# A change to a kernel

A Trainium2 kernel in raw Bass. Each change is traced through the code before it is run; then its result is given, and at the end why.

## The inputs

From the reference program:

~~~python
D_MODEL = 1024
BATCH = 1
SEQ = 1024
DEPTH = 1
DEC_BATCH = 1
DEC_SEQ = 64
PAST_LEN = 1024
CHUNK = 64
Q_BLOCK = 128
MIX_WIDTH = D_MODEL // 2
H_A = 4
DV_A = MIX_WIDTH // H_A
DK_A = DV_A // 2
QK_A = H_A * DK_A
GATE_RANK = 16
GATE_TAU = 16.0
H_B = 8
DH_B = MIX_WIDTH // H_B
N_BRANCH = 2
N_GROUPS = 4
EXPERTS_PER_GROUP = 8
N_EXPERTS = N_GROUPS * EXPERTS_PER_GROUP
TOP_K = 2
D_EXPERT = D_MODEL // 2
MOE_BLOCK = 128
RMS_EPS = 1e-6
SPLIT_POINTS = (QK_A, 2 * QK_A, 2 * QK_A + MIX_WIDTH, 2 * QK_A + 2 * MIX_WIDTH,
                2 * QK_A + 2 * MIX_WIDTH + GATE_RANK, 2 * QK_A + 3 * MIX_WIDTH + GATE_RANK,
                2 * QK_A + 4 * MIX_WIDTH + GATE_RANK, 2 * QK_A + 5 * MIX_WIDTH + GATE_RANK)
IN_WIDTH = 2 * QK_A + 5 * MIX_WIDTH + GATE_RANK + N_BRANCH * D_MODEL
kernel_name = 'gla_stickbreak_hmoe_stream_step'
_drawn_inputs = setup_inputs
def setup_inputs(seed: int = 0) -> dict:
    key = jax.random.key(seed)
    ks = jax.random.split(key, 24)
    f32 = jnp.float32
    def nrm(k, shape, scale):
        return jax.random.normal(k, shape, f32) * scale
    return {
        'x_prompt': nrm(ks[0], (BATCH, SEQ, D_MODEL), 1.0),
        'x_sample': nrm(ks[1], (DEC_BATCH, DEC_SEQ, D_MODEL), 1.0),
        'state_gla': nrm(ks[2], (DEPTH, DEC_BATCH, H_A, DK_A, DV_A), 0.5),
        'cache_sb_k': nrm(ks[3], (DEPTH, DEC_BATCH, PAST_LEN, H_B, DH_B), 1.0),
        'cache_sb_v': nrm(ks[4], (DEPTH, DEC_BATCH, PAST_LEN, H_B, DH_B), 1.0),
        'norm_mix_gain': 1.0 + nrm(ks[5], (DEPTH, D_MODEL), 0.02),
        'w_in': nrm(ks[6], (DEPTH, D_MODEL, IN_WIDTH), D_MODEL ** -0.5),
        'w_gla_gate_up': nrm(ks[7], (DEPTH, GATE_RANK, QK_A), GATE_RANK ** -0.5),
        'b_gla_gate': nrm(ks[8], (DEPTH, QK_A), 0.02),
        'gla_norm_gain': 1.0 + nrm(ks[9], (DEPTH, DV_A), 0.02),
        'w_branch': nrm(ks[10], (DEPTH, N_BRANCH, MIX_WIDTH, D_MODEL), MIX_WIDTH ** -0.5),
        'w_out': nrm(ks[11], (DEPTH, D_MODEL, D_MODEL), D_MODEL ** -0.5),
        'norm_ffn_gain': 1.0 + nrm(ks[12], (DEPTH, D_MODEL), 0.02),
        'w_router_group': nrm(ks[13], (DEPTH, D_MODEL, N_GROUPS), D_MODEL ** -0.5),
        'b_router_group': nrm(ks[14], (DEPTH, N_GROUPS), 0.01),
        'w_router_expert': nrm(ks[15], (DEPTH, D_MODEL, N_EXPERTS), D_MODEL ** -0.5),
        'b_router_expert': nrm(ks[16], (DEPTH, N_EXPERTS), 0.01),
        'w_exp_gate': nrm(ks[17], (DEPTH, N_EXPERTS, D_MODEL, D_EXPERT), D_MODEL ** -0.5),
        'w_exp_up': nrm(ks[18], (DEPTH, N_EXPERTS, D_MODEL, D_EXPERT), D_MODEL ** -0.5),
        'w_exp_down': nrm(ks[19], (DEPTH, N_EXPERTS, D_EXPERT, D_MODEL), D_EXPERT ** -0.5),
        'norm_final_gain': 1.0 + nrm(ks[20], (D_MODEL,), 0.02),
    }
def setup_inputs(seed=0):
    import zlib
    import numpy as np
    out = dict(_drawn_inputs(seed))
    spreads = {}
    factors = {'b_gla_gate': 6.45,
     'b_router_group': 4.42,
     'b_router_expert': 3.395,
     'norm_final_gain': 25.504,
     'gla_norm_gain': 3.158,
     'cache_sb_k': 2.791}
    for name, (base, spread) in spreads.items():
        noise = np.random.default_rng([zlib.crc32(name.encode()), seed]).standard_normal(out[name].shape)
        drawn = base * np.exp(spread * noise) if base else spread * noise
        out[name] = __import__('jax').numpy.asarray(drawn.astype(out[name].dtype))
    for name, factor in factors.items():
        out[name] = (out[name] * factor).astype(out[name].dtype)
    return out
~~~

## The kernel

This version passes the check below. Parts that the changes do not touch are left out, as marked.

~~~python
from contextlib import ExitStack
import numpy as np
import concourse.bass as bass
from concourse import mybir
P = 128
D = 1024
SEQ, DEC, PAST = 1024, 64, 1024
TILES = (SEQ + DEC + P - 1) // P
PROMPT_TILES = SEQ // P
ROWS = TILES * P
SAMPLE = TILES - 1
KD = D // P
MIX = D // 2
H_A, DV = 4, 128
DK = 64
# ... lines 16 to 20 left out
GROUPS, PER_GROUP, EXPERTS = 4, 8, 32
ROUTES = GROUPS + EXPERTS
FF = D // 2
EPS = 1e-6
N = 512
# ... lines 26 to 30 left out
ASSIGNED = 2 * (SEQ + DEC)
BLOCKS = EXPERTS + ASSIGNED // P
# ... lines 33 to 38 left out
I32 = mybir.dt.int32
# ... lines 40 to 53 left out
    def __init__(self, engine, sem, start=0):
        self.engine, self.sem, self.start, self.count = engine, sem, start, 0
# ... lines 56 to 68 left out
def constants_pool(pool, s, iota, tri, made, done):
# ... lines 70 to 84 left out
    for where, op, fill, base, step, mult in selects:
        pool.affine_select(out=where, in_=where, compare_op=op, fill=fill, base=base, pattern=[[step, P]],
                           channel_multiplier=mult).then_inc(done, 1)
    pool.iota(iota[:, 0:EXPERTS], pattern=[[1, EXPERTS]], base=0, channel_multiplier=0).then_inc(done, 1)
    pool.iota(iota[:, EXPERTS:], pattern=[[1, GROUPS]], base=0, channel_multiplier=0).then_inc(done, 1)
    pool.iota(s.assignment[:], pattern=[[P, TILES], [0, 2]], base=0, channel_multiplier=1).then_inc(done, 1)
def constants_vector(dve, s, iota, tri, done, cast):
    dve.wait_ge(done, 9)
# ... lines 93 to 98 left out
    dve.tensor_scalar(s.tri_mid[0:64, :], tri[0:64, :], -1 / GATE_TAU, None, ALU.add).then_inc(cast, 1)
    dve.tensor_copy(s.tri_mid[64:P, :], tri[64:P, :]).then_inc(cast, 1)
def mix_in(nc, s, io):
    SLICES, STAGES, BANKS = 12, 3, 2
# ... lines 103 to 220 left out
        at = ended["prep", m]
# ... lines 222 to 225 left out
        at = ended["z", u]
# ... lines 227 to 231 left out
        before = (pair - 1) * UNITS_PAIR
# ... lines 233 to 241 left out
        at = ended["gate", b]
# ... lines 243 to 248 left out
        before = ended["mix", t - 1] if t else ended["ends",] + 4.0
# ... lines 250 to 259 left out
    with ExitStack() as ctx:
        sb = lambda name, shape, dt=F32: ctx.enter_context(nc.sbuf_tensor(name, shape, dt))
        sem = semaphores(nc, ctx)
# ... lines 263 to 312 left out
        p_bank = ctx.enter_context(nc.psum_tensor("p_bank", [P, BANKS, N], F32))
# ... lines 314 to 401 left out
        def _(sp):
# ... lines 403 to 426 left out
            for _, kind, *what in sp_steps:
# ... lines 428 to 438 left out
                else:
# ... lines 440 to 478 left out
                    elif kind == "state_out":
                        (t,) = what
                        j, out = (1, io["gla_sample"]) if t == SAMPLE else (0, io["gla_prompt"])
                        rows = out.rearrange("a b h k v -> (a b h) k v")
                        sp.wait_ge(stated, t + 1)
                        for g in range(G):
                            for v in range(2):
                                sp.dma_start(rows[2 * g + v], state[v * DK:(v + 1) * DK, j, g]).then_inc(state_out, 16)
# ... lines 487 to 497 left out
        def slice_high(act, n):
            act.wait_ge(w_loaded[n % SLICES], 16 * (n // SLICES + 1))
            cols = slice_columns(n)
            act.activation(w_hi[:, n % SLICES, cols], w_raw[:, n % SLICES, cols], ACT.Copy).then_inc(w_high, 1)
        def ht_high_part(act, t):
            act.wait_ge(x_turned, t + 1)
            n = DEC if t == SAMPLE else P
            act.activation(ht_hi[:, :, t * P:t * P + n], turned_x[t % 2][:, :, 0:n], ACT.Copy).then_inc(ht_high, 1)
        @block.scalar
        def _(act):
# ... lines 508 to 528 left out
            for _, kind, *what in act_steps:
# ... lines 530 to 546 left out
                elif kind == "prep_high":
# ... lines 548 to 550 left out
                    act.activation(qk_hi[:, first * P:(first + n) * P], t_bank[:, prep_turn[m] % 2, 0:n * P],
                                   ACT.Copy).then_inc(qk_high, 1)
# ... lines 553 to 575 left out
                elif kind == "turned":
# ... lines 577 to 583 left out
                    for v in range(2):
                        rows = slice(v * DK, (v + 1) * DK)
                        act.activation(turned_q[rows, t % 2, v], blocks[rows, 0:G], ACT.Copy).then_inc(turned_out, 1)
                    act.activation(turned_k[:, t % 2], blocks[:, G:2 * G], ACT.Copy).then_inc(turned_out, 1)
# ... lines 588 to 599 left out
                else:
                    pair, part = what
                    act.wait_ge(attended, 2 * (pair * UNITS_PAIR + (UNITS_PAIR - 1 if part else FULL)) + 2)
                    if part == 0:
                        if pair:
                            act.wait_ge(o_stored, 16 * pair)
                        act.activation(o_nat[:, 0:PROMPT_TILES].rearrange("p t (h d) -> p h t d", d=DH),
                                       o_bank[:].rearrange("p h (t d) -> p h t d", d=DH), ACT.Copy).then_inc(o_moved, 1)
                    else:
                        act.activation(o_nat[:, SAMPLE].rearrange("p (h d) -> p h d", d=DH), o_bank[:, :, 0:DH],
                                       ACT.Copy).then_inc(o_moved, 1)
        def evacuate(dve, g):
            dve.wait_ge(product, g + 1)
            pos, t = groups[g]
            if ORDER[pos] == RANKS:
                if t == 2:
# ... lines 616 to 619 left out
                    dve.tensor_tensor(out, p_bank[0:RANK, g % BANKS, 0:DEC], out, ALU.add).then_inc(evacuated, 1)
# ... lines 621 to 627 left out
            if t == SAMPLE:
# ... lines 629 to 631 left out
                dve.tensor_tensor(out, p_bank[0:DEC, g % BANKS], out, ALU.add).then_inc(evacuated, 1)
# ... lines 633 to 643 left out
        def _(dve):
# ... lines 645 to 673 left out
            for _, kind, *what in dve_steps:
# ... lines 675 to 696 left out
                elif kind == "bias":
# ... lines 698 to 701 left out
                    dve.tensor_tensor(gate[:, at:at + width], gate_bank(b)[:, 0:width],
                                      bias[:].rearrange("p a n -> p (a n)")[:, 0:width], ALU.add).then_inc(biased, 1)
# ... lines 704 to 758 left out
                elif kind == "reduce":
                    (t,) = what
                    dve.wait_ge(squared_o, t + 1)
                    dve.tensor_reduce(stat_o[:, 0, t], square_o[:].rearrange("p (h v) -> p h v", v=DV), X,
                                      ALU.add).then_inc(summed_sq, 1)
                elif kind == "rescale":
# ... lines 765 to 768 left out
                    dve.tensor_tensor(normed_o[:].rearrange("p (h v) -> p h v", v=DV),
                                      o_bank[:, t % 2].rearrange("p (h v) -> p h v", v=DV),
                                      stat_o[:, 2, t].unsqueeze(2).to_broadcast([P, H_A, DV]), ALU.mult).then_inc(scaled_o, 1)
# ... lines 772 to 780 left out
        def _(pool):
# ... lines 782 to 791 left out
            for _, kind, *what in pool_steps:
# ... lines 793 to 806 left out
                elif kind == "root":
                    (t,) = what
                    pool.wait_ge(summed_sq, t + 1)
                    pool.tensor_scalar(stat_o[:, 1, t], stat_o[:, 0, t], 1.0 / DV, EPS, ALU.mult, ALU.add).then_inc(rooted_o, 1)
# ... lines 811 to 828 left out
        def turn(pe, t):
# ... lines 830 to 835 left out
        def multiply(pe, g, k):
# ... lines 837 to 846 left out
            if ORDER[pos] == RANKS and t == 2:
                out, rows = p_bank[:, g % BANKS, 0:P], rows_of(SAMPLE)
                pe.matmul(out, w_hi[:, j, 0:P], ht_hi[:, k, rows], start=(k == 0), stop=False)
                last = pe.matmul(out, w_lo[:, j, 0:P], ht_hi[:, k, rows], start=False, stop=(k == KD - 1))
            elif t == SAMPLE:
                out, rows = p_bank[:, g % BANKS], rows_of(SAMPLE)
                pe.matmul(out, ht_hi[:, k, rows], w_hi[:, j], start=(k == 0), stop=False)
                last = pe.matmul(out, ht_hi[:, k, rows], w_lo[:, j], start=False, stop=(k == KD - 1))
            elif ORDER[pos] == RANKS:
                width = width_of(g)
                out, rows = p_bank[:, g % BANKS, 0:width], slice(t * N, t * N + width)
# ... lines 858 to 860 left out
            else:
                out, rows = p_bank[:, g % BANKS], rows_of(t)
# ... lines 863 to 1029 left out
def merge(nc, s, io, sb, sem, banks, link):
# ... lines 1031 to 1054 left out
    both, both_last = sb("both", [P, EXPERTS], BF16), sb("both_last", [P, EXPERTS], BF16)
# ... lines 1056 to 1069 left out
    turn = banks[:, 4:6].rearrange("p b (k c) -> p (b k) c", c=P)
# ... lines 1071 to 1091 left out
    def load_tile(sp, t, kind, sample=False):
        if kind == "o":
            sp.dma_start(o_nat[:], io["mixed"][bass.ds(t * P, P), :]).then_inc(o_in, 16)
        elif kind == "gates":
            sp.dma_start(gates[:], io["projected"][bass.ds(t * P, P), COL_GATES:MAIN]).then_inc(gates_in, 16)
        else:
            src = io["x_rows"] if sample else io["x_prompt"]
            sp.dma_start(x_t[:], src[bass.ds(t * P, P), :]).then_inc(x_in, 16)
    def feed(sp, t, gates_next=True, o_after=True, output=True, x_next="prompt"):
# ... lines 1101 to 1106 left out
        if output:
            sp.wait_ge(x_done, t)
            sp.dma_start(io["x_mid"][bass.ds((t - 1) * P, P), :], x_new[:]).then_inc(x_stored, 16)
# ... lines 1110 to 1112 left out
            sp.dma_start(io["h_mid"][bass.ds((t - 1) * P, P), :], h_new[:]).then_inc(h_stored, 16)
# ... lines 1114 to 1127 left out
        feed(sp, 0, output=False)
# ... lines 1129 to 1134 left out
        feed(sp, SAMPLE, gates_next=False, o_after=False, x_next="sample")
        feed(sp, SAMPLE + 1, gates_next=False, o_after=False, x_next=None)
    def first_branch(pe, which):
        for k in range(which * KD // 2, (which + 1) * KD // 2):
            first, final = k % 4 == 0, k % 4 == 3
            pe.wait_ge(w_split, k + 1)
            for n in range(D // N):
                cols = slice(n * N, (n + 1) * N)
# ... lines 1143 to 1146 left out
    def branch(pe, which):
        for n in range(D // N):
            cols = slice(n * N, (n + 1) * N)
# ... lines 1150 to 1155 left out
    def turned(pe, source):
        for k in range(KD):
            last = pe.transpose(turn[:, k], source[:, k * P:(k + 1) * P], s.ident[:])
        return last
    def output_half(pe, n):
        cols = slice(n * N, (n + 1) * N)
# ... lines 1162 to 1246 left out
    def h_evac(act, t):
        act.wait_ge(h_turned_s, t + 1)
        act.activation(h_turned[:], turn[:], ACT.Copy).then_inc(h_out, 1)
    def odds_of(t):
        return (odds_last, pair_last) if isinstance(t, int) and t == SAMPLE else (odds, pair)
    def chance(act, t):
        act.wait_ge(hot_done, t + 1)
        odds, pair = odds_of(t)
        rel = s.group_rel[:, bass.ds(t, 1)].rearrange("p a g -> p (a g)")
        act.activation(odds[:, 0], rel, ACT.Sigmoid).then_inc(chances, 1)
        act.activation(odds[:, 1], rel, ACT.Sigmoid, scale=-1.0).then_inc(chances, 1)
        act.activation(pair[:, 0:1], s.gap[:, bass.ds(t, 1)], ACT.Sigmoid).then_inc(chances, 1)
        act.activation(pair[:, 1:2], s.gap[:, bass.ds(t, 1)], ACT.Sigmoid, scale=-1.0).then_inc(chances, 1)
    def step_act(act, t, branches=True, o_next=True, output=True, routes=True):
        if routes:
            h_evac(act, t - 2)
        if o_next:
            act.wait_ge(o_turned, t + 2)
            act.activation(o_hi[:], turn[:], ACT.Copy).then_inc(o_high, 1)
            act.wait_ge(gates_in, t * 16 + 32)
            act.activation(gates[:], gates[:], ACT.Sigmoid).then_inc(opened, 1)
        if branches:
            act.wait_ge(m_turned, t + 1)
            act.activation(m_hi[:], turn[:], ACT.Copy).then_inc(m_high, 1)
# ... lines 1271 to 1276 left out
    def scalar(act):
# ... lines 1278 to 1280 left out
        for j in range(PIECES):
            if j == 1:
                act.wait_ge(o_turned, 1)
                act.activation(o_hi[:], turn[:], ACT.Copy).then_inc(o_high, 1)
            if j == KD:
# ... lines 1286 to 1288 left out
                act.activation(o_hi[:], turn[:], ACT.Copy).then_inc(o_high, 1)
            if j == KD + KD // 2:
                act.wait_ge(m_turned, 1)
                act.activation(m_hi[:], turn[:], ACT.Copy).then_inc(m_high, 1)
            act.wait_ge(w_loaded[j], 16)
            act.activation(w_hi[j // KD][:, j % KD], w_raw[j // KD][:, j % KD],
                           ACT.Copy).then_inc(w_high, 1)
# ... lines 1296 to 1312 left out
        act.activation(opened_early[:], s.ident[:, 0:1], ACT.Silu)
    def first_peak(dve, chain, values, width, top, number, iota):
        chain.link(dve.tensor_reduce(top, values, X, ALU.max))
        chain.link(dve.scalar_tensor_tensor(cand[:, 0:width], values, top, iota, ALU.is_lt, ALU.add))
        chain.link(dve.tensor_reduce(number, cand[:, 0:width], X, ALU.min))
    def choose(dve, t, base):
# ... lines 1319 to 1321 left out
        chain.mark(dve.tensor_scalar(s.group_rel[:, bass.ds(t, 1)].rearrange("p a g -> p (a g)"), logits[:, EXPERTS:],
                                     peak[:, 0:1], None, ALU.subtract))
        chain.link(dve.tensor_scalar(group_hot[:], iota_g, peak[:, 1:2], MASKED, ALU.not_equal, ALU.mult))
        chain.link(dve.tensor_tensor(open_l[:].rearrange("p (g e) -> p g e", e=PER_GROUP),
                                     logits[:, 0:EXPERTS].rearrange("p (g e) -> p g e", e=PER_GROUP),
                                     group_hot[:].unsqueeze(2).to_broadcast([P, GROUPS, PER_GROUP]), ALU.add))
        for j in range(2):
            number = s.number[:, bass.ds(t * 2 + j, 1)]
            first_peak(dve, chain, open_l[:], EXPERTS, peak[:, 2 + j:3 + j], number, iota_e)
            hot = hot_rows[:, bass.ds(t * 2 + j, 1)].rearrange("p a e -> p (a e)")
            chain.link(dve.tensor_scalar(hot, iota_e, number, None, ALU.is_equal))
            if j == 0:
                chain.link(dve.scalar_tensor_tensor(open_l[:], hot, 3 * MASKED, open_l[:], ALU.mult, ALU.add))
        chain.mark(dve.tensor_tensor(s.gap[:, bass.ds(t, 1)], peak[:, 2:3], peak[:, 3:4], ALU.subtract))
        hots = hot_rows[:, bass.ds(t * 2, 2)]
        chain.link(dve.tensor_scalar(hots, hots, s.valid[:, bass.ds(t, 1)], None, ALU.mult))
        dve.tensor_tensor(both_of(t)[:], hot_rows[:, bass.ds(t * 2, 1)].rearrange("p a e -> p (a e)"),
                          hot_rows[:, bass.ds(t * 2 + 1, 1)].rearrange("p a e -> p (a e)"), ALU.add).then_inc(hot_done, 1)
        return chain.count
    def assign(dve, t, base, counts=y[:, 1, 0:2 * EXPERTS]):
        chain = Chain(dve, place_chain, base)
        dve.wait_ge(counted, t + 1)
        chain.link(dve.tensor_tensor(place[:], counts[:, 0:EXPERTS], s.carry[:], ALU.add))
        dve.tensor_tensor(s.carry[:], s.carry[:], counts[:, EXPERTS:], ALU.add).then_inc(counts_read, 1)
        chain.link(dve.tensor_tensor(picked[:], hot_rows[:, bass.ds(t * 2, 2)],
                                     place[:].unsqueeze(1).to_broadcast([P, 2, EXPERTS]), ALU.mult))
        at = s.at[:, bass.ds(t * 2, 2)]
        chain.link(dve.tensor_reduce(at, picked[:], X, ALU.add))
        chain.mark(dve.tensor_scalar(slot_f[:, 0], at, float(P), float(NOWHERE), ALU.is_ge, ALU.mult))
        chain.link(dve.scalar_tensor_tensor(slot_f[:, 1], s.number[:, bass.ds(t * 2, 2)], 64.0 * P, at, ALU.mult,
                                            ALU.add))
        dve.scalar_tensor_tensor(slot[:, bass.ds(t, 1)].rearrange("p a k -> p (a k)"), slot_f[:, 0],
                                 s.nowhere[:, bass.ds(t, 1)], slot_f[:, 1], ALU.add, ALU.add).then_inc(slots_ready, 1)
        return chain.count
    ROUTE_LINKS, PLACE_LINKS = 17, 5
    def read_logits(dve, t, out=route_out):
        dve.wait_ge(routed, t + 1)
        dve.tensor_tensor(logits[:], out, b_route[:], ALU.add).then_inc(logits_read, 1)
    def mix(dve, t):
# ... lines 1361 to 1366 left out
        dve.tensor_tensor(m[:], m[:], m_b[:], ALU.add).then_inc(m_done, 1)
    def step_dve(dve, t, branches=True, o_next=True, output=True, routes=True):
# ... lines 1369 to 1374 left out
        if o_next:
            dve.wait_ge(o_high, t + 2)
            dve.tensor_tensor(o_lo[:], turn[:], o_hi[:].bitcast(F32), ALU.subtract).then_inc(o_low, 1)
        if output:
# ... lines 1379 to 1381 left out
            dve.tensor_tensor(x_new[:], out[:], x_t[:], ALU.add).then_inc(x_done, 1)
        if branches:
            dve.wait_ge(m_high, t + 1)
            dve.tensor_tensor(m_lo[:], turn[:], m_hi[:].bitcast(F32), ALU.subtract).then_inc(m_low, 1)
        if output:
            dve.wait_ge(squared, t)
            dve.tensor_scalar(stat[:, 1:2], stat[:, 0:1], 1.0 / D, EPS, ALU.mult, ALU.add).then_inc(meaned, 1)
# ... lines 1389 to 1395 left out
    def share(dve, t):
# ... lines 1397 to 1401 left out
        chain.link(dve.tensor_reduce(total[:], odds[:, 0], X, ALU.add))
        chain.link(dve.reciprocal(total[:], total[:]))
        dve.tensor_scalar(entry[:, bass.ds(t, 1), :, 1].rearrange("p a k -> p (a k)"), pair[:], total[:, 0:1], None,
                          ALU.mult).then_inc(share_set, 1)
        assert chain.count == SHARE_LINKS
    def late(dve):
# ... lines 1408 to 1411 left out
        chain.link(dve.tensor_scalar(blocks_i[:], s.carry[:], float(P - 1), None, ALU.add))
        chain.link(dve.tensor_scalar(blocks_i[:], blocks_i[:], 7, None, ALU.arith_shift_right))
        chain.link(dve.tensor_scalar(extra, blocks_i[:], -1.0, 0.0, ALU.add, ALU.max))
        chain.link(dve.memset(zero, 0.0))
        chain.link(dve.tensor_tensor_scan(upto, extra, zero, zero[:, 0:1], ALU.add, ALU.add))
        chain.link(dve.tensor_tensor(start, upto, extra, ALU.subtract))
        chain.link(dve.tensor_scalar(start, start, float(EXPERTS - 1), float(P), ALU.add, ALU.mult))
        chain.link(dve.tensor_tensor(late_pick, hot_rows[:], start.unsqueeze(1).to_broadcast([P, 2 * TILES, EXPERTS]),
                                     ALU.mult))
        pick = late_f[:].rearrange("p t k -> p (t k)")
        chain.link(dve.tensor_reduce(pick, late_pick, X, ALU.add))
        chain.link(dve.tensor_tensor(pick, pick, s.at[:], ALU.add))
        early = late_pick[:, 0, 0:2 * TILES]
        chain.link(dve.tensor_scalar(early, s.at[:], float(P), float(NOWHERE), ALU.is_lt, ALU.mult))
        chain.link(dve.tensor_tensor(late_slot[:].rearrange("p t k -> p (t k)"), pick, early, ALU.add))
        more = BLOCKS + 1 - EXPERTS
        chain.link(dve.tensor_tensor(behind, upto[0:1, :].unsqueeze(1).to_broadcast([1, more, EXPERTS]),
                                     s.iota[0:1, 0:more].unsqueeze(2).to_broadcast([1, more, EXPERTS]), ALU.is_le))
        chain.link(dve.tensor_reduce(owner_f[:, EXPERTS:], behind, X, ALU.add))
        chain.link(dve.tensor_scalar(owner_f[:, EXPERTS:], owner_f[:, EXPERTS:], float(EXPERTS - 1), None, ALU.min))
        chain.link(dve.tensor_copy(owner_f[:, 0:EXPERTS], s.iota[0:1, 0:EXPERTS]))
        chain.link(dve.tensor_copy(s.owner[:, 0:BLOCKS + 1], owner_f[:]))
        pairs = s.owner[:, BLOCKS + 1:BLOCKS + 2]
        chain.link(dve.tensor_scalar(pairs, upto[0:1, EXPERTS - 1:EXPERTS], 1.0, None, ALU.add))
        dve.tensor_scalar(pairs, pairs, 1, None, ALU.arith_shift_right).then_inc(late_ready, 1)
    def scatter(pool, slots, t, done):
        rows = DEC if t == SAMPLE else P
        for j in range(2):
            pool.indirect_dma_start(io["slot_table"], bass.IndirectOffsetOnAxis(ap=slots[0:rows, t, j:j + 1], axis=0),
                                    entry[0:rows, t, j], None, bounds_check=SLOTS - 1,
                                    oob_is_err=False).then_inc(done, 16)
    def vector(dve):
# ... lines 1444 to 1446 left out
        for j in range(PIECES):
            if j == 1:
                dve.wait_ge(o_high, 1)
                dve.tensor_tensor(o_lo[:], turn[:], o_hi[:].bitcast(F32), ALU.subtract).then_inc(o_low, 1)
            if j == KD:
                mix(dve, 0)
                dve.wait_ge(o_high, 2)
                dve.tensor_tensor(o_lo[:], turn[:], o_hi[:].bitcast(F32), ALU.subtract).then_inc(o_low, 1)
# ... lines 1455 to 1457 left out
            if j == KD + KD // 2:
                dve.wait_ge(m_high, 1)
                dve.tensor_tensor(m_lo[:], turn[:], m_hi[:].bitcast(F32), ALU.subtract).then_inc(m_low, 1)
# ... lines 1461 to 1468 left out
        dve.tensor_tensor(x_new[:], out[:], x_t[:], ALU.add).then_inc(x_done, 1)
        dve.wait_ge(squared, TILES)
        dve.tensor_scalar(stat[:, 1:2], stat[:, 0:1], 1.0 / D, EPS, ALU.mult, ALU.add).then_inc(meaned, 1)
# ... lines 1472 to 1501 left out
    def late_scatter(pool):
        pool.wait_ge(late_ready, 1)
        more = pool.value_load(s.owner[0:1, BLOCKS + 1:BLOCKS + 2])
# ... lines 1505 to 1514 left out
def experts(nc, s, io, sb, sem, banks, link):
# ... lines 1516 to 1518 left out
    LATER = BLOCKS + 1 - EXPERTS
# ... lines 1520 to 1523 left out
    x_nat = s.place(nc, "x_nat", [P, D], F32, 24 * N)[:]
    y_out = s.place(nc, "y_out", [P, D], F32, 24 * N + D)[:]
    x_second = s.place(nc, "x_second", [P, D], F32, 24 * N + 2 * D)[:]
    opened = s.place(nc, "opened", [P, FF], F32, 24 * N + 3 * D)
    hidden = s.place(nc, "hidden", [P, FF], F32, 24 * N + 3 * D + FF)
    x_hi = s.place(nc, "x_hi", [P, KD, P], F32R, 4 * KD * D + 8 * D)
    x_lo = s.place(nc, "x_lo", [P, KD, P], F32R, 4 * KD * D + 9 * D)
# ... lines 1531 to 1545 stand in the diff
        sem("later_in"), sem("later_turned"), sem("later_frame"), sem("later_share"))
    rows_zeroed = sem("rows_zeroed")
    loaded = (s.first_loaded, [sem(f"we_loaded_odd{j}") for j in range(6)])
    high = [sem(f"we_high{j}") for j in range(6)]
    split = [sem(f"we_split{j}") for j in range(6)]
    first_gathered, gathered, x_turned, x_high, x_low = sem("first_gathered"), sem("gathered"), sem("x_turned"), sem("x_high"), sem("x_low")
    gu_used, d_used = sem("gu_used"), sem("d_used")
    gate_open, a_done, a_turned, a_high, a_low = (sem("gate_open"), sem("a_done"), sem("a_turned"), sem("a_high"),
                                                  sem("a_low"))
    y_moved, y_scattered = sem("y_moved"), sem("y_scattered")
    gather_set, scatter_set = sem("gather_set"), sem("scatter_set")
    gather_begun, scatter_begun, rows_begun, slots_begun = sem("gather_begun"), sem("scatter_begun"), sem("rows_begun"), sem("slots_begun")
    def count_of(engine):
# ... lines 1559 to 1567 stand in the diff
    def load_gates(sp, b, odd, expert):
        for j in (G0, U0, G1, U1):
            sp.wait_ge(gu_used, b * 4 + (j - 3))
            load_piece(sp, j, odd, expert)
    def load_downs(sp, b, odd, expert):
# ... lines 1573 to 1575 left out
    def owner_of(sp, b):
        return sp.value_load(s.owner[0:1, bass.ds(b, 1)], min_val=0, max_val=EXPERTS - 1)
    def sync(sp):
        sp.wait_ge(link.out_done, TILES)
        sp.wait_ge(link.x_done, TILES)
        for j in (G0, U0, G1, U1):
# ... lines 1582 to 1589 stand in the diff
        load_gates(sp, 3, 1, 3)
        load_downs(sp, 2, 0, 2)
        end = count_of(sp)
        with sp.Fori(4, end, 2) as i:
            for b, odd in ((i, 0), (i + 1, 1)):
                load_gates(sp, b, odd, owner_of(sp, b))
                load_downs(sp, b - 1, 1 - odd, owner_of(sp, b - 1))
# ... lines 1597 to 1610 stand in the diff
        last.then_inc(x_turned, 1)
    def gate_up(pe, i, odd, rows_next=x_nat):
        pe.wait_ge(x_low, i + 1)
        pe.wait_ge(a_done, i)
        for j in (G0, U0, G1, U1):
            pe.wait_ge(split[j], i + 2)
            for kk in range(HALF):
                k = (j // 2) * HALF + kk
                cols = slice(kk * FF, (kk + 1) * FF)
# ... lines 1620 to 1626 left out
    def down(pe, i, odd, last_block=False):
# ... lines 1628 to 1630 left out
        for half, j in enumerate((G0, U0) if last_block else (D0, D1)):
            pe.wait_ge(split[j], i + (3 if last_block else 2))
            for kk in range(2):
                k = half * 2 + kk
                for n in range(2):
                    cols = slice(kk * D + n * N, kk * D + (n + 1) * N)
                    out = y[:, n * N:(n + 1) * N]
                    pe.matmul(out, a_hi[:, k], w_hi[:, j, cols], start=(k == 0), stop=False)
                    pe.matmul(out, a_hi[:, k], w_lo[odd][:, D0 + half, cols], start=False, stop=False)
                    last = pe.matmul(out, a_lo[:, k], w_hi[:, j, cols], start=False, stop=(k == FK - 1))
            last.then_inc(d_used, 1)
    def turn_hidden(pe, i):
        pe.wait_ge(a_done, i + 1)
        pe.wait_ge(a_low, i)
        for k in range(FK):
            last = pe.transpose(turn_a[:, k], hidden[:, k * P:(k + 1) * P], s.ident[:])
        last.then_inc(a_turned, 1)
    def tensor(pe):
# ... lines 1649 to 1657 stand in the diff
        gate_up(pe, 0, 0, x_second)
        turn_hidden(pe, 0)
        gate_up(pe, 1, 1)
        down(pe, 0, 0)
# ... lines 1662 to 1667 stand in the diff
            for b, odd in ((i, 0), (i + 1, 1)):
                gate_up(pe, b, odd)
                down(pe, b - 1, 1 - odd)
                turn_hidden(pe, b)
        gate_up(pe, end - 2, 0)
# ... lines 1673 to 1675 left out
        link.spread_rows(pe, banks[:, 7, 0:P])
        down(pe, end - 2, 0)
        turn_hidden(pe, end - 1)
        link.shared_rows(pe, y_out, turn_x)
        down(pe, end - 1, 1, last_block=True)
    def high_part(act, j, b, odd):
# ... lines 1682 to 1686 left out
        act.activation(w_hi[:, j], w_raw[odd][:, j], ACT.Copy).then_inc(high[j], 1)
    def last_high(act, j, slot, end):
        act.wait_ge(loaded[1][j], end * 8)
        act.wait_ge(gu_used, end * 4 + (slot + 1))
        act.activation(w_hi[:, slot], w_raw[1][:, j], ACT.Copy).then_inc(high[slot], 1)
    def first_high(act, j):
        act.wait_ge(s.first_loaded[j], 16)
        act.activation(w_hi[:, j], w_raw[0][:, j], ACT.Copy).then_inc(high[j], 1)
    def zero_rows(pool):
        pool.memset(x_nat, 0.0).then_inc(rows_zeroed, 1)
        pool.memset(x_second, 0.0).then_inc(rows_zeroed, 1)
        pool.wait_ge(rows_zeroed, 2)
    link.first_high, link.zero_rows = first_high, zero_rows
    link.x_second, link.x_nat, link.y_out = x_second, x_nat, y_out
    def rows_high(act, i):
        act.wait_ge(x_turned, i + 1)
        act.wait_ge(gu_used, i * 4 + 4)
        act.activation(x_hi[:], turn_x[:], ACT.Copy).then_inc(x_high, 1)
# ... lines 1705 to 1707 left out
        act.activation(opened[:], gu[:, 0], ACT.Silu).then_inc(gate_open, 1)
    def hidden_high(act, i):
        act.wait_ge(a_turned, i + 1)
        act.wait_ge(d_used, i * 2 + 2)
        act.activation(a_hi[:], turn_a[:], ACT.Copy).then_inc(a_high, 1)
# ... lines 1713 to 1719 stand in the diff
            hidden_high(act, i - 1)
            if y_before:
                move_y(act, i - 2, first_y)
            if first_down:
# ... lines 1724 to 1733 left out
            high_part(act, U1, i + 1, 1 - odd)
        if not before:
            first_high(act, D0)
        else:
# ... lines 1738 to 1757 stand in the diff
            for b, odd in ((i, 1), (i + 1, 0)):
                block_act(act, b, odd)
        move_y(act, end - 3)
        hidden_high(act, end - 2)
# ... lines 1762 to 1767 left out
        move_y(act, end - 2, done=link.prev_moved)
# ... lines 1769 to 1790 left out
    def block_dve(dve, i, odd, before=True, more=True):
# ... lines 1792 to 1802 left out
    def vector(dve):
# ... lines 1804 to 1811 left out
        block_dve(dve, 0, 0, before=False)
        link.late(dve)
        end = count_of(dve)
# ... lines 1815 to 1821 left out
        link.slot_lists(dve, frame[:, bass.ds(end - 2, 2)], share[:, bass.ds(end - 2, 2)])
        hide(dve, end - 1)
        low_part(dve, D1, end, 1, U0)
        link.match_slots(dve, banks[:, 7, 0:P])
# ... lines 1826 to 1834 left out
        for o in range(7, TILES):
            link.norm_rows(dve, o)
        link.norm_slots(dve, 0)
        link.norm_slots(dve, 1)
# ... lines 1839 to 1869 stand in the diff
        link.late_scatter(pool)
        pool.dma_start(later[:], io["slot_table"][EXPERTS * P:SLOTS, :].rearrange("(b p) a -> b p a", p=P)).then_inc(
            later_in, 16)
        set_gather(pool, 3)
        gather(pool, 3)
        pool.wait_ge(later_frame, 1)
        set_gather(pool, 4)
        end = count_of(pool)
# ... lines 1878 to 1881 left out
            set_gather(pool, i + 3)
        scatter_y(pool, end - 5)
        gather(pool, end - 1)
        set_scatter(pool, end - 4)
# ... lines 1886 to 1892 stand in the diff
    ORDER = (SAMPLE, *range(SAMPLE))
    rows = [link.x_second] + [s.place(nc, f"x_final{o}", [P, D], F32, (o - 1) * D)[:] for o in range(1, TILES)]
    x_slots, out_slots = [link.m_b[:], link.x_nat], [link.h_new[:], link.y_out]
    square, gain = link.m, link.gain
    stat = sb("stat_final", [P, 3, TILES + 2])
    at, at_prompt, at_sample = sb("slot_at", [P, 2], I32), sb("slot_at_prompt", [P, 2], I32), sb("slot_at_sample", [P, 2], I32)
    weight, number, only, shifted = (sb("slot_weight", [P, 2]), sb("slot_number", [P, 2]), sb("slot_only", [P, 2]),
                                     sb("slot_shifted", [P, 2]))
# ... lines 1901 to 1905 left out
    listed, list_chain, spread_turned = sem("slots_listed"), sem("slot_list_chain"), sem("spread_turned")
# ... lines 1907 to 1917 left out
    def load_rows(sp, orders):
        for o in orders:
            t, h = ORDER[o], height(o)
            sp.dma_start(rows[o][0:h], io["x_mid"][t * P:t * P + h, :]).then_inc(x_in[o], 16)
    def sync(sp):
        for o, t in enumerate(ORDER):
            sp.wait_ge(normed, o + 1)
            if t == SAMPLE:
                sp.dma_start(io["y_sample"][0], rows[o][0:DEC]).then_inc(sample_rows, 16)
            else:
                sp.dma_start(io["y_prompt"][0, t * P:(t + 1) * P, :], rows[o]).then_inc(prompt_rows, 16)
# ... lines 1929 to 1931 left out
    def square_of(act, order, x, column, h=P):
# ... lines 1933 to 1935 left out
        act.activation(stat[0:h, 1, column:column + 1], stat[0:h, 0, column:column + 1], ACT.Copy, bias=EPS).then_inc(meaned, 1)
    def square_rows(act, o):
        act.wait_ge(x_in[o], 16)
        square_of(act, SQUARES[o], rows[o][0:height(o)], o, height(o))
    def square_slots(act, w):
        act.wait_ge((prev_added, last_added)[w], 1)
        square_of(act, SQUARES[f"slots{w}"], x_slots[w], TILES + w)
    lists = Link()
    def slot_lists(dve, frames, shares):
        chain = lists.chain = Chain(dve, list_chain)
        dve.tensor_copy(weight[:], shares).then_inc(listed, 1)
        dve.tensor_copy(at[:], frames).then_inc(listed, 1)
        chain.link(dve.tensor_copy(number[:], frames))
        dve.tensor_copy(spread[:], number[:, 1:2].to_broadcast([P, P])).then_inc(listed, 1)
    def match_slots(dve, spread_t):
# ... lines 1951 to 1956 left out
        chain.link(dve.scalar_tensor_tensor(only[:, 0:1], twice[:], float(NOWHERE), number[:, 0:1], ALU.mult, ALU.add))
        dve.tensor_copy(at_prompt[:], only[:]).then_inc(placed, 1)
        chain.link(dve.tensor_scalar(shifted[:], only[:], float(SEQ), float(NOWHERE), ALU.is_lt, ALU.mult))
        chain.link(dve.tensor_tensor(shifted[:], shifted[:], only[:], ALU.add))
        dve.tensor_scalar(at_sample[:], shifted[:], float(SEQ), None, ALU.subtract).then_inc(placed, 1)
    def spread_rows(pe, spread_t):
        pe.wait_ge(listed, 3)
        pe.transpose(spread_t, spread[:], s.ident[:]).then_inc(spread_turned, 1)
# ... lines 1965 to 1971 left out
    def add_prev(dve):
        dve.wait_ge(slots_in[0], 16)
        dve.wait_ge(prev_moved, 1)
        dve.tensor_tensor(x_slots[0], x_slots[0], link.y_out, ALU.add).then_inc(prev_added, 1)
    def add_shared(dve, shared):
        dve.wait_ge(slots_in[1], 16)
        dve.wait_ge(shared_done, 1)
        dve.tensor_tensor(x_slots[1], x_slots[1], shared.rearrange("p k c -> p (k c)"), ALU.add).then_inc(shared_added, 1)
    def add_last(dve, y):
        dve.wait_ge(shared_added, 1)
        dve.scalar_tensor_tensor(x_slots[1], y[:], weight[:, 1:2], x_slots[1], ALU.mult, ALU.add).then_inc(last_added, 1)
    def norm_rows(dve, o):
        if o == 0:
            dve.wait_ge(gain_in, 16)
        h = slice(0, height(o))
        dve.wait_ge(rooted, SQUARES[o] + 1)
        dve.scalar_tensor_tensor(rows[o][h], rows[o][h], stat[h, 2, o:o + 1], gain[h], ALU.mult, ALU.mult).then_inc(normed, 1)
    def norm_slots(dve, w):
        column = TILES + w
        dve.wait_ge(rooted, SQUARES[f"slots{w}"] + 1)
# ... lines 1992 to 2001 left out
    def gpsimd(pool, last_frame, last_prompt, last_sample):
        def gather_slots(w):
            pool.indirect_dma_start(x_slots[w], None, io["x_mid"], bass.IndirectOffsetOnAxis(ap=at[:, w:w + 1], axis=0),
                                    bounds_check=last_frame, oob_is_err=False).then_inc(slots_in[w], 16)
        def store_slots(w, out, where, last):
            pool.indirect_dma_start(out, bass.IndirectOffsetOnAxis(ap=where[:, w:w + 1], axis=0), out_slots[w], None,
                                    bounds_check=last, oob_is_err=False).then_inc(slots_stored, 16)
        pool.wait_ge(listed, 3)
# ... lines 2010 to 2034 left out
def feed_forward(nc, s, io):
    with ExitStack() as ctx:
        sb = lambda name, shape, dt=F32: ctx.enter_context(nc.sbuf_tensor(name, shape, dt))
        sem = semaphores(nc, ctx)
# ... lines 2039 to 2041 left out
        banks = ctx.enter_context(nc.psum_tensor("banks_ffn", [P, 8, N], F32))
        link = Link()
        merge_sync, merge_tensor, merge_scalar, merge_vector, merge_gpsimd = merge(nc, s, io, sb, sem, banks, link)
        expert_sync, expert_tensor, expert_scalar, expert_vector, expert_gpsimd = experts(nc, s, io, sb, sem, banks, link)
# ... lines 2046 to 2071 left out
SCRATCH = {"projected": ((ROWS, MAIN), F32), "x_rows": ((ROWS, D), F32), "mixed": ((ROWS, D), F32),
           "x_mid": ((ROWS, D), F32), "h_mid": ((ROWS, D), F32), "slot_table": ((SLOTS, 2), F32)}
class Shared:
    def __init__(self, nc, ctx):
        sb = lambda name, shape, dt=F32: ctx.enter_context(nc.sbuf_tensor(name, shape, dt))
        self.ident, self.ident_b = sb("ident", [P, P]), sb("ident_b", [P, P], BF16)
# ... lines 2078 to 2083 left out
        self.assignment, self.rank_t = sb("assignment", [P, TILES, 2], I32), sb("rank_t", [RANK, ROWS])
        self.group_rel, self.gap = sb("group_rel", [P, TILES, GROUPS]), sb("gap", [P, TILES])
        self.number, self.at, self.carry = sb("number", [P, 2 * TILES]), sb("at", [P, 2 * TILES]), sb("carry", [P, EXPERTS])
        self.first_loaded = [ctx.enter_context(nc.semaphore(f"we_first_loaded{j}")) for j in range(6)]
        self.owner = sb("owner", [1, BLOCKS + 2], I32)
# ... lines 2089 to 2092 left out
    io = {**ins, **outs, **scratch}
# ... lines 2094 to 2103 left out
def laid_out(inputs):
# ... lines 2105 to 2107 left out
    w_main = np.concatenate([w_in[:, :lr], w_in[:, lr + RANK:]], axis=1)
    w_main = np.ascontiguousarray(w_main.reshape(D, CHUNKS, N).transpose(1, 0, 2)).reshape(CHUNKS * D, N)
    pieces = np.empty((EXPERTS, 6, P, 4 * N), np.float32)
    halves = pieces[:, 0:4].reshape(EXPERTS, 2, 2, P, 4, FF)
    for which, name in enumerate(("w_exp_gate", "w_exp_up")):
        halves[:, :, which] = a[name].reshape(EXPERTS, 2, 4, P, FF).transpose(0, 1, 3, 2, 4)
    pieces[:, 4:6] = a["w_exp_down"].reshape(EXPERTS, 2, 2, P, D).transpose(0, 1, 3, 2, 4).reshape(EXPERTS, 2, P, 2 * D)
    pieces = pieces.reshape(EXPERTS * 6 * P, 4 * N)
    return {
# ... lines 2117 to 2122 left out
        "w_router": np.concatenate([a["w_router_expert"][0], a["w_router_group"][0]], axis=1),
# ... lines 2124 to 2139 left out
~~~

## The check

Each version is built for the chip and then run in the instruction-level simulator with its race detector on. The run must end, and the outputs must be finite and agree with the reference within bounds. A version can fail by a data race, a semaphore race, a deadlock, NaN or inf, wrong values, a read of memory that it has not written, or a refusal by the build. The simulator fills memory that was never written with NaN and refuses most reads of bytes that still belong to an earlier tile.

## Change 1, to the kernel above

~~~diff
--- before.py
+++ after.py
@@ -1531,15 +1531,17 @@
     a_hi = s.place(nc, "a_hi", [P, FK, P], F32R, 4 * KD * D + 10 * D)
     a_lo = s.place(nc, "a_lo", [P, FK, P], F32R, 4 * KD * D + 10 * D + FF)
     table, later = sb("table", [EXPERTS, P, 2]), sb("later", [LATER, P, 2])
-    spread_table, slots_spread = sb("spread_table", [EXPERTS, 2, P]), sem("slots_spread")
     frame, share = sb("frame", [P, BLOCKS + 1], I32), sb("share", [P, BLOCKS + 1])
-    gather_at, scatter_at = sb("gather_at", [P, 1], I32), sb("scatter_at", [P, 1], I32)
+    half_frame = sb("half_frame", [P // 2, 2, BLOCKS + 1], I32)
+    gather_at, scatter_at = sb("gather_at", [P // 2, 2], I32), sb("scatter_at", [P // 2, 2], I32)
     gu = banks[:, 0:2]
     y = banks[:, 2:4].rearrange("p b n -> p (b n)")
     turn_x = banks[:, 4:6].rearrange("p b (k c) -> p (b k) c", c=P)
     turn_a = banks[:, 6].rearrange("p (k c) -> p k c", c=P)
     listed = banks[:, 7, 0:2 * EXPERTS].rearrange("p (a e) -> p a e", a=2)
     listed_later = banks[:, 7, 2 * EXPERTS:2 * EXPERTS + 2 * LATER].rearrange("p (a e) -> p a e", a=2)
+    halves = banks[0:P // 2, 7, P:P + 2 * EXPERTS].rearrange("p (a e) -> p a e", a=2)
+    halves_later = banks[0:P // 2, 7, 2 * P:2 * P + 2 * LATER].rearrange("p (a e) -> p a e", a=2)
     table_in, table_turned, frame_ready, share_ready = (
         sem("table_in"), sem("table_turned"), sem("frame_ready"), sem("share_ready"))
     later_in, later_turned, later_frame, later_share = (
@@ -1559,9 +1561,6 @@
         engine.wait_ge(link.late_ready, 1)
         pairs = engine.value_load(s.owner[0:1, BLOCKS + 1:BLOCKS + 2], min_val=0, max_val=(BLOCKS + 1 - EXPERTS) // 2)
         return pairs * 2 + EXPERTS
-    def spread_slots(act):
-        act.activation(spread_table[:].rearrange("b a (lane turn) -> b a lane turn", lane=16),
-                       table[:].rearrange("b (turn lane) a -> b a lane turn", lane=16), ACT.Copy).then_inc(slots_spread, 1)
     def load_piece(sp, j, odd, expert):
         _, source = expert_piece(s, io, j, expert)
         sp.dma_start(w_raw[odd][:, j], source).then_inc(loaded[odd][j], 16)
@@ -1582,8 +1581,8 @@
             load_piece(sp, j, 1, 1)
         sp.wait_ge(link.scattered, 16 * 2 * TILES)
         sp.dma_start(table[:], io["slot_table"][0:EXPERTS * P, :].rearrange("(b p) a -> b p a", p=P)).then_inc(table_in, 16)
-        sp.wait_ge(first_gathered, 16)
-        sp.wait_ge(gathered, 16)
+        sp.wait_ge(first_gathered, 32)
+        sp.wait_ge(gathered, 32)
         for j in (D0, D1):
             load_piece(sp, j, 1, 1)
         load_gates(sp, 2, 0, 2)
@@ -1597,14 +1596,14 @@
         load_downs(sp, end - 1, 1, owner_of(sp, end - 1))
         sp.wait_ge(gu_used, end * 4)
         sp.sem_inc(rows_begun, 1)
-        sp.wait_ge(y_scattered, end * 16 - 32)
+        sp.wait_ge(y_scattered, end * 32 - 64)
         sp.sem_inc(rows_begun, 1)
         link.load_rows(sp, range(TILES))
     def turn_rows(pe, i, rows=x_nat, first=False):
         if first:
-            pe.wait_ge(first_gathered, 16)
+            pe.wait_ge(first_gathered, 32)
         else:
-            pe.wait_ge(gathered, i * 16)
+            pe.wait_ge(gathered, i * 32)
             pe.wait_ge(x_low, i)
         for k in range(KD):
             last = pe.transpose(turn_x[:, k], rows[:, k * P:(k + 1) * P], s.ident[:])
@@ -1649,9 +1648,12 @@
         pe.sem_inc(gu_used, 4)
         pe.sem_inc(d_used, 2)
         pe.wait_ge(link.x_done, TILES)
-        pe.wait_ge(slots_spread, 1)
+        pe.wait_ge(table_in, 16)
         for a in range(2):
-            pe.transpose(listed[:, a], spread_table[:, a], s.ident[0:EXPERTS, 0:EXPERTS]).then_inc(table_turned, 1)
+            slots = slice(a * (P // 2), (a + 1) * (P // 2))
+            pe.transpose(halves[:, a], table[:, slots, 0], s.ident[0:EXPERTS, 0:EXPERTS]).then_inc(table_turned, 1)
+        for a in range(2):
+            pe.transpose(listed[:, a], table[:, :, a], s.ident[0:EXPERTS, 0:EXPERTS]).then_inc(table_turned, 1)
         keep_awake(pe, s, link.unread, 30)
         turn_rows(pe, 0, first=True)
         keep_awake(pe, s, link.unread, 14)
@@ -1662,6 +1664,8 @@
         turn_hidden(pe, 1)
         pe.wait_ge(later_in, 16)
         for a in range(2):
+            slots = slice(a * (P // 2), (a + 1) * (P // 2))
+            pe.transpose(halves_later[:, a], later[:, slots, 0], s.ident[0:LATER, 0:LATER]).then_inc(later_turned, 1)
             pe.transpose(listed_later[:, a], later[:, :, a], s.ident[0:LATER, 0:LATER]).then_inc(later_turned, 1)
         end = count_of(pe)
         with pe.Fori(2, end - 2, 2) as i:
@@ -1713,7 +1717,7 @@
     def move_y(act, i, first=False, done=None):
         act.wait_ge(d_used, i * 2 + 4)
         if not first:
-            act.wait_ge(y_scattered, i * 16)
+            act.wait_ge(y_scattered, i * 32)
         act.activation(y_out, y[:], ACT.Copy, scale=share[:, bass.ds(i, 1)]).then_inc(done or y_moved, 1)
     def block_act(act, i, odd, before=True, y_before=True, first_y=False, more=True, first_down=False):
         if before:
@@ -1738,20 +1742,20 @@
             high_part(act, D0, i, odd)
     def scalar(act):
         act.sem_inc(y_moved, 1)
-        act.wait_ge(table_in, 16)
-        spread_slots(act)
-        act.wait_ge(table_turned, 2)
-        act.activation(frame[:, 0:EXPERTS], listed[:, 0], ACT.Copy).then_inc(frame_ready, 1)
+        act.wait_ge(table_turned, 4)
+        act.activation(half_frame[:, :, 0:EXPERTS], halves, ACT.Copy).then_inc(frame_ready, 1)
+        act.activation(frame[:, 0:EXPERTS], listed[:, 0], ACT.Copy).then_inc(share_ready, 1)
         act.activation(share[:, 0:EXPERTS], listed[:, 1], ACT.Copy).then_inc(share_ready, 1)
         act.wait_ge(link.x_stored, 16 + 16 * TILES)
         rows_high(act, 0)
         block_act(act, 0, 0, before=False, y_before=False)
         block_act(act, 1, 1, y_before=False, first_down=True)
-        act.wait_ge(later_turned, 2)
-        act.activation(frame[:, EXPERTS:], listed_later[:, 0], ACT.Copy).then_inc(later_frame, 1)
+        act.wait_ge(later_turned, 4)
+        act.activation(half_frame[:, :, EXPERTS:], halves_later, ACT.Copy).then_inc(later_frame, 1)
+        act.activation(frame[:, EXPERTS:], listed_later[:, 0], ACT.Copy).then_inc(later_share, 1)
         act.activation(share[:, EXPERTS:], listed_later[:, 1], ACT.Copy).then_inc(later_share, 1)
-        act.wait_ge(share_ready, 1)
-        act.wait_ge(later_share, 1)
+        act.wait_ge(share_ready, 2)
+        act.wait_ge(later_share, 2)
         block_act(act, 2, 0, first_y=True)
         end = count_of(act)
         with act.Fori(3, end - 1, 2) as i:
@@ -1839,31 +1843,36 @@
     def gpsimd(pool):
         last_frame = pool.to_reg(SEQ + DEC - 1)
         def gather_rows(pool, at, rows, done=gathered):
-            pool.indirect_dma_start(rows, None, io["h_mid"], bass.IndirectOffsetOnAxis(ap=at, axis=0),
-                                    bounds_check=last_frame, oob_is_err=False).then_inc(done, 16)
+            for a in range(2):
+                half = slice(a * (P // 2), (a + 1) * (P // 2))
+                pool.indirect_dma_start(rows[half], None, io["h_mid"], bass.IndirectOffsetOnAxis(ap=at[:, a], axis=0),
+                                        bounds_check=last_frame, oob_is_err=False).then_inc(done, 16)
         def set_gather(pool, i):
-            pool.wait_ge(gathered, i * 16 - 16)
-            pool.tensor_copy(gather_at[:], frame[:, bass.ds(i, 1)]).then_inc(gather_set, 1)
+            pool.wait_ge(gathered, i * 32 - 32)
+            pool.tensor_copy(gather_at[:].unsqueeze(2), half_frame[:, :, bass.ds(i, 1)]).then_inc(gather_set, 1)
         def gather(pool, i):
             pool.wait_ge(gather_set, i - 1)
             pool.wait_ge(x_turned, i)
             pool.sem_inc(gather_begun, 1)
-            gather_rows(pool, gather_at[:], x_nat)
+            gather_rows(pool, gather_at[:].unsqueeze(2), x_nat)
         def set_scatter(pool, i, first=False):
             if not first:
-                pool.wait_ge(y_scattered, i * 16)
-            pool.tensor_copy(scatter_at[:], frame[:, bass.ds(i, 1)]).then_inc(scatter_set, 1)
+                pool.wait_ge(y_scattered, i * 32)
+            pool.tensor_copy(scatter_at[:].unsqueeze(2), half_frame[:, :, bass.ds(i, 1)]).then_inc(scatter_set, 1)
         def scatter_y(pool, i):
             pool.wait_ge(scatter_set, i + 1)
             pool.wait_ge(y_moved, i + 2)
             pool.sem_inc(scatter_begun, 1)
-            pool.indirect_dma_start(io["x_mid"], bass.IndirectOffsetOnAxis(ap=scatter_at[:], axis=0), y_out, None,
-                                    bounds_check=last_frame, oob_is_err=False, compute_op=ALU.add).then_inc(y_scattered, 16)
+            for a in range(2):
+                half = slice(a * (P // 2), (a + 1) * (P // 2))
+                pool.indirect_dma_start(io["x_mid"], bass.IndirectOffsetOnAxis(ap=scatter_at[:, a:a + 1], axis=0),
+                                        y_out[half], None, bounds_check=last_frame, oob_is_err=False,
+                                        compute_op=ALU.add).then_inc(y_scattered, 16)
         pool.wait_ge(frame_ready, 1)
         pool.wait_ge(link.h_stored, 16 + 16 * TILES)
         pool.wait_ge(link.x_stored, 16 + 16 * TILES)
-        gather_rows(pool, frame[:, 0:1], x_nat, first_gathered)
-        gather_rows(pool, frame[:, 1:2], x_second)
+        gather_rows(pool, half_frame[:, :, 0:1], x_nat, first_gathered)
+        gather_rows(pool, half_frame[:, :, 1:2], x_second)
         set_scatter(pool, 0, first=True)
         set_gather(pool, 2)
         gather(pool, 2)
@@ -1886,7 +1895,7 @@
         scatter_y(pool, end - 4)
         set_scatter(pool, end - 3)
         scatter_y(pool, end - 3)
-        pool.wait_ge(y_scattered, end * 16 - 32)
+        pool.wait_ge(y_scattered, end * 32 - 64)
         pool.sem_inc(slots_begun, 1)
     return sync, tensor, scalar, vector, gpsimd
 def final(nc, s, io, sb, sem, link):
~~~

### Trace

1. Hunks in order.
 - Allocation: `spread_table` and `slots_spread` go. `half_frame` [64, 2, 50] I32 arrives, `gather_at` and `scatter_at` become [64, 2], and PSUM views `halves` and `halves_later` are added in bank 7.
 - `spread_slots` is removed.
 - Sync: gather waits 16→32, and the `y_scattered` wait becomes `end * 32 - 64`.
 - `turn_rows`: waits 32 and `i * 32`.
 - PE: waits on `table_in`, makes four transposes for `table` and four for `later`.
 - ACT: waits 4 and 4, extra copies, `share_ready` 2, `later_share` 2, and `move_y` at `i * 32`.
 - Pool: every gather and scatter splits into two 64-row DMAs; the counts double.

2. Sizes and columns. `BLOCKS` = 32 + 2176 // 128 = 49, so `LATER` = 18 and `half_frame` has 50 columns. In bank 7, `listed` takes columns 0–63, `listed_later` 64–99, `halves` 128–191, and `halves_later` 256–291, all below 512 and disjoint. SBUF per partition: 1024 bytes of `spread_table` leave, 400 bytes and two 4-byte growths come. Space shrinks.

3. Does the slot order stay consistent after the permutation goes? The old `spread_table` put slot turn*16+lane at position lane*8+turn, for both frame and share. Now `pe.transpose(halves[:, a], table[:, slots, 0], ...)` takes [32, 64] to [64, 32], so `half_frame[p, a, b]` = table[b, 64a+p, 0]. `listed[:, a]` gives frame[p, b] and share[p, b] = table[b, p, ·]. Gather half a writes `rows[half]`, partitions 64a..64a+63, from indices on partitions 0–63. Row 64a+p thus holds the token of slot 64a+p, and `move_y` scales it by share[64a+p]. Scatter uses the same pairing. The later blocks use `later[:, slots, 0]` with the same halves. The mapping agrees.

4. Transpose operands. The new inputs step 2 elements along the row with partitions 0–31 (or 0–17), and the identity slice matches those heights. The outputs start at partition 0, with 64 rows for `halves` and `halves_later` and 128 for `listed`. The remaining line `later[:, :, a]` has the same step. Each transpose overwrites its own columns and accumulates nothing, so `has_written` bits carry no partial sum here.

5. Who fills `table` before PE reads it? `pe.wait_ge(table_in, 16)` replaces the wait through ACT; SP's single DMA increments `table_in` by 16, after `link.scattered` is complete. The removed ACT block also carried `act.wait_ge(table_in, 16)`; ACT now waits `table_turned` 4, and all four increments follow PE's wait. No cycle appears: SP reaches the table load without needing PE's transposes.

6. Bank 7, PE against ACT. First phase: the four transposes complete before ACT passes `table_turned` 4, then ACT makes three copies. Could PE's later transposes meet ACT still reading `listed`? PE comes to them after gate_up(0), turn_hidden(0), gate_up(1), down(0) and turn_hidden(1); gate_up(0) needs x_low, which needs ACT's `rows_high(act, 0)`, issued after the three copies. The Trainium skill states ScalarE's queue is strict FIFO, and the PE path then runs through several more ACT results. Second phase: `later_turned` 4 counts all four of the loop's increments, so ACT starts after PE's last write. `keep_awake` writes `link.unread`, whose bank is not printed.

7. Is `half_frame` written before each read? `frame_ready` 1 follows the copy into columns 0–31, and Pool waits it before columns 0, 1, 2 and 3 are used. Columns 32–49 are written with `later_frame`, and Pool waits `later_frame` 1 before `set_gather(pool, 4)`, hence before every later column. `halves` [64, 2, 32] equals `half_frame[:, :, 0:EXPERTS]`; `halves_later` [64, 2, 18] equals the rest.

8. `frame` now has no `frame_ready` of its own; its reader is `slot_lists` on DVE. Its copy increments `share_ready` (or `later_share`), and ACT waits both at 2 before `block_act(act, 2, ...)`. DVE's `slot_lists` at end - 2, with end at least 32, comes after blocks whose ACT results it must consume. Both semaphores are incremented only by ACT and 2 is their full total, so neither half can stand in for the other. DVE's left-out lines near there are not visible.

9. Gather counts. Block 0 adds 32 to `first_gathered`; PE and SP wait the full 32. Block 1 adds 32 to `gathered`. `set_gather(2)` waits 2*32-32 = 32: block 1 complete. `gather(2)` brings 64, and PE's `turn_rows` 2 waits 64. Middle, i = 20: set waits 608 = 19*32, PE waits 640. Last, i = end-1: total 32(end-1), matching PE. The DMA engines of the two halves share one semaphore, and the skill warns that intermediate counts prove nothing; every wait is for the sum of both. The next block's gather cannot add early: it needs the previous set's wait and `x_turned` i.

10. Scatter counts. `set_scatter(i)` waits 32i, so scatters 0..i-1 finished reading `scatter_at`. `move_y(i)` waits 32i before rewriting `y_out`. For i = 0 the first flag skips; for i = 1, 32; for end-3, 32(end-3). Both end waits are 32(end-2), the total after scatters 0..end-3; `scatter_y(pool, end - 3)` is the last printed. With end up to 50 the peak is 1536, reached by increments of 16.

11. Do the two halves' accumulating scatters race in `x_mid`? They are issued back to back, and the skill warns that an accumulate beside another access of the same bytes loses additions. A block belongs to one expert; `choose` gives a token two distinct experts (the first choice is masked by `3 * MASKED` before the second) and `assign` gives distinct places. So the 128 valid rows are different tokens and the halves touch disjoint rows; empty slots are skipped by `bounds_check` with `oob_is_err=False`. A checker taking the whole tensor as written would object, but the printed `scatter` already issues pairs into `slot_table` without a wait, to disjoint rows. Successive blocks stay ordered by `set_scatter`.

12. Index operand shapes. `gather_at[:].unsqueeze(2)` is [64, 2, 1], `at[:, a]` is [64, 1]; `half_frame[:, :, 0:1][:, a]` is [64, 1]; `scatter_at[:, a:a + 1]` is [64, 1]. Data are [64, 1024]. The Pool copies are [64, 2, 1] both sides, in SBUF, within Pool's reach. For indices on partitions 0–63 beside data on 64–127 the Trainium skill does not say; the index list is a separate operand from the data.

13. Weighing. The riskiest access is the pair of unordered accumulating scatters, closed by distinct tokens per block and by `pool.wait_ge(y_scattered, i * 32)`. Counts, shapes and mapping agree throughout. Remaining doubt sits in left-out waits and in how the checker sees two indirect accumulates. The forecast is that it passes.

Verdict before the run: it passes the check (chance of passing: 81 in 100).

### Result

The version passed the check. It also gave the right result on a Trainium2 chip.

## Why change 1 passed

A near version failed with a data race:

~~~text
PsumBankConflict: PSUM bank conflict (core 0): Activation READ(banks_ffn) and the earlier PE WRITE(banks_ffn) both use PSUM bank 7, partitions 0-31, and nothing orders them: the earlier instruction is PE instruction #5062 and engine Activation is only synchronized with PE instructions through #5060.
Prior Instruction I-9241 :  PE Matmult out=[dt.float32@banks_ffn_set+3616:[[4096, 128], [1, 32]]] in=[dt.float32@ident_set:[[128, 32], [1, 32]], dt.float32@table_set+1:[[256, 32], [2, 128]]] start_tensor_calc=True stop_tensor_calc=True is_transpose=True tile_size=(32, 128) tile_position=(0, 0)  update:S[table_turned]++1
[cut]
~~~

From that version to this one:

~~~diff
--- before.py
+++ after.py
@@ -1743,7 +1743,6 @@
     def scalar(act):
         act.sem_inc(y_moved, 1)
-        act.wait_ge(table_turned, 2)
+        act.wait_ge(table_turned, 4)
         act.activation(half_frame[:, :, 0:EXPERTS], halves, ACT.Copy).then_inc(frame_ready, 1)
-        act.wait_ge(table_turned, 4)
         act.activation(frame[:, 0:EXPERTS], listed[:, 0], ACT.Copy).then_inc(share_ready, 1)
         act.activation(share[:, 0:EXPERTS], listed[:, 1], ACT.Copy).then_inc(share_ready, 1)
~~~

The place most easily broken is PSUM bank 7, which PE fills with four transposes while ACT empties it. `halves` sits in columns 128–191 and `listed` in columns 0–63: different columns, one bank, both reaching partitions 0–31. The rule, stated in the PSUM skill page and applied in the message, is that PE and ACT must be ordered by bank and quadrant, not by address.

What keeps it right is `act.wait_ge(table_turned, 4)` placed before the first copy, `act.activation(half_frame[:, :, 0:EXPERTS], halves, ACT.Copy)`. All four transposes increment `table_turned`, so ACT makes none of the three copies until the last of these four writes is done.

The near version waited for 2 there and for 4 only after that copy. Its message names an ACT read of bank 7 and PE instruction #5062, with ACT synchronized only through #5060. The PE operand `table_set+1` with step 2 and 128 elements is `table[:, :, 1]`, the last of the four transposes; its update is on `table_turned`. The ACT instruction is cut from the message; it must be the `halves` copy, the only one of the three that stands between the wait for 2 and the wait for 4.

The later group has the same form and `act.wait_ge(later_turned, 4)`.

The trace in hindsight. Step 6 decided it: "the four transposes complete before ACT passes `table_turned` 4". Recounted: 32(end-2) equals `end * 32 - 64`; `half_frame` is 2 × 50 × 4 = 400 bytes; bank 7's column ranges are disjoint. Step 13 ranked the two accumulating scatters as riskiest, while the near version failed at the wait of step 6. The result settles step 11's doubt about the checker and step 12's about indices on partitions 0–63 beside data on 64–127; the chip run gave right results too. Steps 6 and 8 leaned partly on left-out lines: the bank of `link.unread`, and DVE's waits before `slot_lists`.

To carry over. When a change adds transposes into a PSUM bank that another engine empties, check that the first read of that bank waits for the last write to the same bank and quadrant that is not itself ordered after that read, even where the columns are disjoint.
